# A change to a kernel

A Trainium2 kernel in Tile for eight cores. Each change is traced through the code before it is run; then its result is given, and at the end why.

## The inputs

From the reference program:

~~~python
D_MODEL = 1024
BATCH = 1
SEQ = 512
DEPTH = 2
N_MIXERS = 2
N_CONV_LAYERS = (DEPTH + 1) // 2
N_SGU_LAYERS = DEPTH // 2
CONV_WIDTH = 3
SGU_WIDTH = 2 * D_MODEL
SGU_HEADS = 8
SGU_HEAD_DIM = SGU_WIDTH // SGU_HEADS
CHUNK = 128
N_EXPERTS = 16
N_GROUPS = 4
EXPERTS_PER_GROUP = N_EXPERTS // N_GROUPS
TOP_K = 2
EXPERT_FF = D_MODEL // 2
DEEPNORM_ALPHA = (2 * DEPTH) ** 0.25
DEEPNORM_BETA = (8 * DEPTH) ** -0.25
LN_EPS = 1e-5
kernel_name = 'hybrid_conv_sgu_grouped_moe_deepnorm'
_drawn_inputs = setup_float32
def setup_float32(seed: int = 0) -> dict:
    key = jax.random.key(0)
    ks = jax.random.split(key, 20)
    f32 = jnp.float32
    D, E, F = D_MODEL, N_EXPERTS, EXPERT_FF
    nrm = lambda k, shape, scale: jax.random.normal(k, shape, f32) * scale
    return {
        'x': nrm(ks[0], (BATCH, SEQ, D), 1.0),
        'a_w_in': nrm(ks[1], (N_CONV_LAYERS, D, 3 * D), D ** -0.5),
        'a_conv_w': nrm(ks[2], (N_CONV_LAYERS, CONV_WIDTH, D), CONV_WIDTH ** -0.5),
        'a_w_out': nrm(ks[3], (N_CONV_LAYERS, D, D), D ** -0.5 * DEEPNORM_BETA),
        'b_w_in': nrm(ks[4], (N_SGU_LAYERS, D, 2 * SGU_WIDTH), D ** -0.5),
        'b_ln_g': 1.0 + nrm(ks[5], (N_SGU_LAYERS, SGU_WIDTH), 0.02),
        'b_ln_b': nrm(ks[6], (N_SGU_LAYERS, SGU_WIDTH), 0.02),
        'b_ws': nrm(ks[7], (N_SGU_LAYERS, SGU_HEADS, CHUNK, CHUNK), CHUNK ** -0.5),
        'b_bs': 1.0 + nrm(ks[8], (N_SGU_LAYERS, SGU_HEADS, CHUNK), 0.1),
        'b_w_out': nrm(ks[9], (N_SGU_LAYERS, SGU_WIDTH, D), SGU_WIDTH ** -0.5 * DEEPNORM_BETA),
        'router_w': nrm(ks[10], (D, E), D ** -0.5),
        'router_bias': nrm(ks[11], (E,), 0.01),
        'moe_w_gate': nrm(ks[12], (DEPTH, E, D, F), D ** -0.5),
        'moe_w_up': nrm(ks[13], (DEPTH, E, D, F), D ** -0.5),
        'moe_w_down': nrm(ks[14], (DEPTH, E, F, D), F ** -0.5 * DEEPNORM_BETA),
        'ln_mix_g': 1.0 + nrm(ks[15], (DEPTH, D), 0.02),
        'ln_mix_b': nrm(ks[16], (DEPTH, D), 0.02),
        'ln_ffn_g': 1.0 + nrm(ks[17], (DEPTH, D), 0.02),
        'ln_ffn_b': nrm(ks[18], (DEPTH, D), 0.02),
    }
def setup_float32(seed=0):
    import zlib
    import numpy as np
    out = dict(_drawn_inputs(seed))
    spreads = {}
    factors = {'b_ln_g': 3.956, 'b_ln_b': 5.588}
    for name, (base, spread) in spreads.items():
        noise = np.random.default_rng([zlib.crc32(name.encode()), seed]).standard_normal(out[name].shape)
        drawn = base * np.exp(spread * noise) if base else spread * noise
        out[name] = __import__('jax').numpy.asarray(drawn.astype(out[name].dtype))
    for name, factor in factors.items():
        out[name] = (out[name] * factor).astype(out[name].dtype)
    return out
def setup_inputs():
    return {k: jnp.asarray(v).astype(jnp.bfloat16) for k, v in setup_float32(0).items()}
~~~

## The kernel

This version passes the check below. Parts that the changes do not touch are left out, as marked.

~~~python
import numpy as np
import ml_dtypes
import concourse.bass as bass
from contextlib import ExitStack, contextmanager
from concourse import mybir
F32 = mybir.dt.float32
I32 = mybir.dt.int32
BF = mybir.dt.bfloat16
ALU = mybir.AluOpType
ACT = mybir.ActivationFunctionType
AX = mybir.AxisListType
GROUPS = [list(range(8))]
ALPHA = 4.0 ** 0.25
EPS = 1e-5
C = 112
ROUNDS = (512 + C - 1) // C - 1
PIECES = ((0, 256), (256, 384), (384, 512))
def input_shard_spec():
    a = ("core_a", "core_b", "hbm")
    return {
        "a_conv_w": (None, None, a),
        "b_ln_g": (None, a),
        "b_ln_b": (None, a),
        "b_ws": (None, a, None, None),
        "b_bs": (None, a, None),
        "moe_w_gate": (None, a, None, None),
        "moe_w_up": (None, a, None, None),
        "moe_w_down": (None, a, None, None),
    }
def const_table():
    t = np.zeros((128, 4 * 128), np.float32)
    p = np.arange(128)
    t[p, p] = 1.0
    t[:, 128:256] = (p[:, None] < p[None, :])
    t[:, 256:384] = ((p[:, None] % 64) == (p[None, :] % 64)) / 1024.0
    t[:, 384:512] = p[None, :] + 1.0
    return t.astype(ml_dtypes.bfloat16)
def sel_table():
    t = np.zeros((16, 8, 128), np.float32)
    for v in range(8):
        for h in range(2):
            t[2 * v + h, v, h * 64:(h + 1) * 64] = 1.0
    return t.reshape(16, 1024).astype(ml_dtypes.bfloat16)
def kernel(tc, ins, outs):
    nc = tc.nc
    V, S, PE, G = nc.vector, nc.scalar, nc.tensor, nc.gpsimd
# ... lines 47 to 49 left out
    def after(inst, on, why="order"):
        tc.add_manual_dep(inst.ins, on.ins.name,
                          mybir.DependencyInfo(mybir.DependencyClass.Sync, mybir.DependencyReason.DATA), reason=why)
        return inst
    def follows(inst, on):
        tc.add_manual_dep(inst.ins, on.ins.name,
                          mybir.DependencyInfo(mybir.DependencyClass.NoSync, mybir.DependencyReason.DATA), reason="issue order")
    with ExitStack() as st:
        cp = st.enter_context(tc.sbuf_pool(name="consts", bufs=1))
        wk = st.enter_context(tc.sbuf_pool(name="work", bufs=1))
        sm = st.enter_context(tc.sbuf_pool(name="small", bufs=2))
        pp = st.enter_context(tc.psum_pool(name="ps", bufs=1))
        pw_ = st.enter_context(tc.psum_pool(name="warm", bufs=1))
        def bank(dt=F32, tag="bank"):
            n = 512 if dt == F32 else 1024
            return pp.tile([128, n], dt, tag=tag, name="bank", bufs=4 if tag == "bank" else 3)
        scr = pw_.tile([128, 512], F32, name="scr")
        filler = cp.tile([128, 512], BF, name="filler")
        V.memset(filler[:], 0.0)
        def warm(n, on=None):
            for i in range(n):
                m = PE.matmul(scr[:], lhsT=filler[:, 0:128], rhs=filler[:], start=True, stop=True)
                if on is not None:
                    after(m, on)
        def pulse(on, n=448):
            after(PE.matmul(scr[:, 0:n], lhsT=filler[:, 0:128], rhs=filler[:, 0:n], start=True, stop=True), on)
            return on
        dum = cp.tile([1, 1], F32, name="dum")
        def preload(func, src):
            S.activation(out=dum[:], in_=src, func=func)
        cst = cp.tile([128, 512], BF, name="cst")
        nc.scalar.dma_start(out=cst[:], in_=table[:])
        pid = nc.sync.partition_id()
        every = [cp.tile([128, 4, 512], BF, name=f"every{h}") for h in range(2)]
        ga = cp.tile([128, 4, 2], F32, name="ga")
        gA = cp.tile([128, 8, 64], BF, name="gA")
        x2T = [cp.tile([128, 2, 2, 512], BF, name=f"x2T{f}", tag=f"x2{f}") for f in range(2)]
        xr = [cp.tile([128, 2, 1024], BF, name=f"xr{j}", tag=f"rv{j}") for j in range(2)]
        w_in = cp.tile([128, 3, 8, 128], BF, name="w_in")
        wv = ins["a_w_in"][0].rearrange("(k p) (g c) -> g p k c", p=128, g=3)
        def load_x(j, eng):
            eng.dma_start(out=xr[j // 2][:, j % 2], in_=ins["x"][0, j * 128:(j + 1) * 128, :])
        def load_win(g, k0, k1):
            nc.sync.dma_start(out=w_in[:, g, k0:k1], in_=wv[g][:, k0:k1, bass.ds(pid * 128, 128)])
        load_x(0, nc.scalar)
        load_x(1, nc.scalar)
        preload(ACT.Sigmoid, filler[0:1, 0:1])
        load_win(1, 0, 8)
        load_x(2, nc.sync)
        load_x(3, nc.sync)
        load_win(2, 0, 8)
        load_win(0, 0, 4)
        load_win(0, 4, 8)
        rows = cp.tile([16, 512], BF, name="rows")
        rw = cp.tile([128, 8, 16], BF, name="rw")
        cw = cp.tile([128, 3], BF, name="cw")
        xo = cp.tile([128, 512], BF, name="xo")
        rb = cp.tile([64, 16], BF, name="rb")
        sel8 = cp.tile([16, 8, 128], BF, name="sel8")
        with nc.allow_non_contiguous_dma(reason="small vectors"):
            nc.gpsimd.dma_start(out=cw[:], in_=ins["a_conv_w"][0].rearrange("w c -> c w"))
            nc.gpsimd.dma_start(out=sel8[:].rearrange("p a b -> p (a b)"), in_=stable[:])
            for n, nm in enumerate(("ln_mix_g", "ln_mix_b", "ln_ffn_g", "ln_ffn_b")):
                nc.gpsimd.dma_start(out=rows[n * 4:(n + 1) * 4], in_=ins[nm].rearrange("l (h f) -> (l h) f", h=2))
            nc.sync.dma_start(out=rw[:], in_=ins["router_w"].rearrange("(k p) e -> p k e", p=128))
            nc.gpsimd.dma_start(out=rb[:], in_=ins["router_bias"].rearrange("(o e) -> o e", o=1).broadcast_to([64, 16]))
        wsr = cp.tile([128, 128], BF, name="wsr")
        grow = cp.tile([128, 256], BF, name="grow")
        bb = cp.tile([2, 256], BF, name="bb")
        sb2 = cp.tile([2, 4, 128], BF, name="sb2")
        V.memset(bb[:], 1.0)
        with nc.allow_non_contiguous_dma(reason="small vectors"):
            nc.scalar.dma_start(out=wsr[:], in_=ins["b_ws"][0, 0])
            nc.scalar.dma_start(out=sb2[1:2], in_=ins["b_bs"][0, 0:1, :].unsqueeze(1).broadcast_to([1, 4, 128]))
        for h in range(2):
            nc.sync.dma_start(out=xo[h * 64:(h + 1) * 64], in_=ins["x"][0][bass.ds(pid * 64, 64), h * 512:(h + 1) * 512])
        w_out = [cp.tile([128, 4, 1024], BF, name=f"w_out{q}", tag=f"so{q + 2}") for q in range(2)]
        wov = ins["a_w_out"][0].rearrange("(k p) d -> p k d", p=128)
        nc.sync.dma_start(out=w_out[0][:], in_=wov[:, 0:4])
        nc.sync.dma_start(out=w_out[1][:, 0:2], in_=wov[:, 4:6])
        nc.sync.dma_start(out=w_out[1][:, 2:4], in_=wov[:, 6:8])
        def load(t, src, on=None):
            d = nc.sync.dma_start(out=t, in_=src)
            return after(d, on) if on is not None else d
        wg, wu, wd = {}, {}, {}
        def load_gu(l, e, on):
            wg[l, e] = cp.tile([128, 8, 512], BF, name=f"wg{l}{e}", tag=f"wg{e}")
            wu[l, e] = cp.tile([128, 8, 512], BF, name=f"wu{l}{e}", tag=f"wu{e}")
            load(wg[l, e][:], ins["moe_w_gate"][l, e].rearrange("(k p) f -> p k f", p=128), on)
            load(wu[l, e][:], ins["moe_w_up"][l, e].rearrange("(k p) f -> p k f", p=128), on)
        def load_d(l, e, on):
            wd[l, e] = cp.tile([128, 4, 1024], BF, name=f"wd{l}{e}", tag=f"wd{e}")
            load(wd[l, e][:], ins["moe_w_down"][l, e].rearrange("(k p) f -> p k f", p=128), on)
        sg_in = cp.tile([128, 2, 8, 256], BF, name="sg_in")
# ... lines 144 to 146 left out
        def load_sgin(on):
            for g in (1, 0):
                load(sg_in[:, g], sv[g][:, :, bass.ds(pid * 256, 256)], on)
        def load_sgout(q, on):
            sg_out[q] = cp.tile([128, 4, 1024], BF, name=f"sg_out{q}", tag=f"so{q}")
            load(sg_out[q][:], sov[:, q * 4:(q + 1) * 4], on)
        with nc.allow_non_contiguous_dma(reason="small vectors"):
            nc.sync.dma_start(out=grow[:], in_=ins["b_ln_g"][0:1, :].broadcast_to([128, 256]))
            nc.sync.dma_start(out=bb[0:1], in_=ins["b_ln_b"][0:1, :])
        idb = cst[:, 0:128]
        ub = cst[:, 128:256]
        iota1 = cst[:, 384:384 + C]
        ones = cp.tile([128, 128], BF, name="ones")
        V.memset(ones[:], 1.0)
        warm(5)
        idf = cp.tile([128, 128], F32, name="idf")
        V.tensor_copy(idf[:], idb)
        pair = cp.tile([128, 128], F32, name="pair")
        V.tensor_copy(pair[:], cst[:, 256:384])
        cwf = cp.tile([128, 3], F32, name="cwf")
        V.tensor_copy(cwf[:], cw[:])
        dg = cp.tile([128, 3, 128], BF, name="dg")
# ... lines 169 to 171 left out
        ida = cp.tile([128, 2, 128], BF, name="ida")
        V.tensor_scalar(out=ida[:, 0], in0=idf[:], scalar1=a_hi, scalar2=None, op0=ALU.mult)
        V.tensor_scalar(out=ida[:, 1], in0=idf[:], scalar1=ALPHA - a_hi, scalar2=None, op0=ALU.mult)
        mhalf = cp.tile([128, 4], F32, name="mhalf")
        V.memset(mhalf[:], -0.5)
        onef = cp.tile([128, 128], F32, name="onef")
        V.memset(onef[:], 1.0)
        w4 = cp.tile([64, 4], F32, name="w4")
        for i in range(4):
            V.memset(w4[:, i:i + 1], float(4 - i))
        tie = cp.tile([64, 4, 4, 4], F32, name="tie")
# ... lines 183 to 185 left out
        thr = cp.tile([1, ROUNDS], F32, name="thr")
        for i in range(ROUNDS):
            V.memset(thr[:, i:i + 1], float((i + 1) * C))
        box = {}
        @contextmanager
        def exchanges(**named):
            with tc.collective(replica_groups=GROUPS, shared_outs=[t[:] for t in named.values()], sems=len(named)) as cc:
                box["cc"] = cc
                box["sem"] = dict(zip(named, cc.sems))
                yield
        def send(name, whole, kind, parts):
            n = 0
            for dst, src, pat, sizes in parts:
                n += box["cc"].remote_dma_broadcast_einops(dst, src, remote_sem=box["sem"][name], sizes=sizes or None, **{kind: pat})
            box["cc"].wait_inc(box["sem"][name], n, acquire=[whole])
        lnv = {}
        def ln_head(accs, logits=None):
            r = wk.tile([128, 512], F32, name="ln_r")
            junk = wk.tile([128, 512], BF, name="ln_junk")
            n = len(accs) + 1
            pst = bank()
            s12 = sm.tile([128, 2, n], F32, name=f"ln_s{n}")
            G.memset(s12[:, 0, n - 1:n], 0.0)
            G.memset(s12[:, 1, n - 1:n], EPS * 512)
            if logits is not None:
                pl, w = logits
                yT = wk.tile([128, 4, 128], F32, name="yT")
            for i, (lo, hi, p) in enumerate(accs):
                sl = slice(lo, hi)
                V.tensor_scalar(out=r[:, sl], in0=p, scalar1=1.0, scalar2=0.0, op0=ALU.mult, op1=ALU.add,
                                accum_out=s12[:, 0, i:i + 1])
                if i < n - 2:
                    S.activation(out=junk[:, sl], in_=r[:, sl], func=ACT.Square, accum_out=s12[:, 1, i:i + 1])
                else:
                    V.scalar_tensor_tensor(out=junk[:, sl], in0=r[:, sl], scalar=1.0, in1=r[:, sl], op0=ALU.mult,
                                           op1=ALU.mult, accum_out=s12[:, 1, i:i + 1])
                if logits is not None:
                    c0, c1 = lo // 128, hi // 128
                    pt = bank()
                    for c in range(c0, c1):
                        PE.transpose(pt[:, (c - c0) * 128:(c - c0 + 1) * 128], r[:, c * 128:(c + 1) * 128], idf[:])
                    S.copy(yT[:, c0:c1].rearrange("p a b -> p (a b)"), pt[:, 0:hi - lo])
            pi = PE.matmul(pst[:, 0:2 * n], lhsT=pair[:], rhs=s12[:].rearrange("p a b -> p (a b)"), start=True, stop=True)
            if logits is not None:
                for c in range(4):
                    for h in range(2):
                        box["pl"] = m = PE.matmul(pl[0:64, 0:16], lhsT=yT[:, c, h * 64:(h + 1) * 64], rhs=w[:, h, c],
                                                  start=(c == 0 and h == 0), stop=(c == 3 and h == 1))
                        if c == h == 0:
                            tc.add_manual_dep(m.ins, pi.ins.name, mybir.DependencyInfo(
                                mybir.DependencyClass.NoSync, mybir.DependencyReason.DATA), reason="statistics first")
            return r, (pst, n)
        def ln_mid(r, pst, g, keep=0):
            pst, n = pst
            mm = sm.tile([128, 2], F32, name="ln_mm")
            mi = V.tensor_reduce(out=mm[:], in_=pst[:, 0:2 * n].rearrange("p (a b) -> p a b", a=2), axis=AX.X, op=ALU.add)
            mu = mm[:, 0:1]
            box["mi"] = mi
            if keep:
                warm(keep, mi)
            nv = sm.tile([128, 1], F32, name="ln_nv")
            V.scalar_tensor_tensor(out=nv[:], in0=mu, scalar=mu, in1=mm[:, 1:2], op0=ALU.mult,
                                   op1=ALU.subtract, reverse1=True)
            rs = sm.tile([128, 1], F32, name="ln_rs")
            G.tensor_tensor(out=rs[:], in0=nv[:], in1=mhalf[:, 0:1], op=ALU.pow)
            t = wk.tile([128, 512], F32, name="ln_t")
            box["t"] = V.scalar_tensor_tensor(out=t[:], in0=r[:], scalar=mu, in1=g, op0=ALU.subtract, op1=ALU.mult)
            return mu, rs, t
        def ln_split(t, rs, b):
            y = wk.tile([128, 512], F32, name="ln_y")
            V.scalar_tensor_tensor(out=y[:], in0=t[:], scalar=rs[:], in1=b, op0=ALU.mult, op1=ALU.add)
            hi = wk.tile([128, 512], BF, name="y_hi")
            lo = wk.tile([128, 512], BF, name="y_lo")
            S.mul(hi[:], y[:], ALPHA)
            V.scalar_tensor_tensor(out=lo[:], in0=y[:], scalar=ALPHA, in1=hi[:], op0=ALU.mult, op1=ALU.subtract)
            return ((idb, hi), (idb, lo))
        def resid_into(p, lo, hi, res):
            for i, (m, y) in enumerate(res):
                PE.matmul(p, lhsT=m, rhs=y[:, lo:hi], start=(i == 0), stop=False)
        def overflow(l, nr, pos, acc):
            with tc.If(nr > 0):
                posr = sm.tile([128, 4, 2], F32, name="posr")
                V.tensor_scalar(out=posr[:], in0=pos[:], scalar1=float(-C), scalar2=None, op0=ALU.add)
                with tc.For_i(0, nr, 1):
                    P = wk.tile([128, 4, 2, C], BF, name="P2", tag="P")
                    Pg = wk.tile([128, 4, 2, C], BF, name="Pg2", tag="vn")
                    for j in range(4):
                        for e in range(2):
                            V.tensor_scalar(out=P[:, j, e], in0=iota1, scalar1=posr[:, j, e:e + 1], scalar2=None, op0=ALU.is_equal)
                            V.tensor_scalar(out=Pg[:, j, e], in0=iota1, scalar1=posr[:, j, e:e + 1],
                                            scalar2=ga[:, j, e:e + 1], op0=ALU.is_equal, op1=ALU.mult)
                    V.tensor_scalar(out=posr[:], in0=posr[:], scalar1=float(-C), scalar2=None, op0=ALU.add)
                    xg = wk.tile([128, 8, 2 * C], BF, name="xg2", tag="xg")
                    for k2 in range(4):
                        pg = bank()
                        for kk in range(2):
                            h, c = divmod(k2 * 2 + kk, 4)
                            for j in range(4):
                                PE.matmul(pg[:, kk * 2 * C:(kk + 1) * 2 * C], lhsT=every[h][:, j, c * 128:(c + 1) * 128],
                                          rhs=P[:, j].rearrange("p e c -> p (e c)"), start=(j == 0), stop=(j == 3))
                        V.tensor_copy(xg[:, 2 * k2:2 * k2 + 2].rearrange("p a b -> p (a b)"), pg[:, 0:4 * C])
# ... lines 287 to 290 left out
                    PT = wk.tile([C, 2, 4, 128], BF, name="PT2", tag="tT")
                    V.tensor_copy(PT[:].rearrange("p a b c -> p (a b c)"), pT[0:C, :])
                    ys = []
                    for e in range(2):
                        pa, pb = bank(), bank()
                        for w, p in ((wg[l, e], pa), (wu[l, e], pb)):
                            for k in range(8):
                                PE.matmul(p[0:C], lhsT=xg[:, k, e * C:(e + 1) * C], rhs=w[:, k], start=(k == 0), stop=(k == 7))
                        sg = wk.tile([C, 512], F32, name="sg2", tag="sg", bufs=2)
                        S.activation(out=sg[:], in_=pa[0:C], func=ACT.Silu)
                        hh = wk.tile([C, 512], BF, name="hh", tag="WTr")
                        V.tensor_tensor(out=hh[:], in0=pb[0:C], in1=sg[:], op=ALU.mult)
# ... lines 303 to 305 left out
                        hT = wk.tile([128, 4, C], BF, name="hT2", tag="hT", bufs=2)
                        V.tensor_copy(hT[:].rearrange("p a b -> p (a b)"), ph[:, 0:4 * C])
                        ye = wk.tile([C, 1024], BF, name=f"ye2{e}", tag=("ln_r", "yT")[e])
# ... lines 309 to 323 left out
        uf = cp.tile([128, 128], BF, name="uf")
        V.tensor_tensor(out=uf[:], in0=ub, in1=idb, op=ALU.add)
        WT = cp.tile([128, 128], BF, name="WT")
        def spatial():
            pw = bank(BF, "cmb")
            PE.transpose(pw[:, 0:128], wsr[:], idb)
            box["WT"] = V.tensor_tensor(out=WT[:], in0=pw[:, 0:128], in1=uf[:], op=ALU.mult)
            pS = bank(tag="cmb")
            PE.matmul(pS[0:1, 0:128], lhsT=ones[:, 0:1], rhs=WT[:], start=True, stop=True)
            S.copy(sb2[0:1], pS[0:1, 0:128].unsqueeze(1).broadcast_to([1, 4, 128]))
        def moe(accs, l):
            pl = bank()
            r, pst = ln_head(accs, (pl, gW[l]))
            mu, rs, t = ln_mid(r, pst, lnv[0, l][:])
            warm(5, box["pl"])
            z = sm.tile([64, 16], F32, name="z")
            V.scalar_tensor_tensor(out=z[:], in0=wsb[:, l, 0], scalar=mu[0:64, 0:1], in1=pl[0:64, 0:16], op0=ALU.mult,
                                   op1=ALU.subtract, reverse1=True)
            V.scalar_tensor_tensor(out=z[:], in0=z[:], scalar=rs[0:64], in1=wsb[:, l, 1], op0=ALU.mult, op1=ALU.add)
            yb = wk.tile([128, 512], BF, name="yb")
            tr = wk.tile([128, 512], F32, name="ln_tr")
            S.mul(tr[:, 256:512], t[:, 256:512], rs[:])
            G.tensor_tensor(out=yb[:, 256:512], in0=tr[:, 256:512], in1=lnv[1, l][:, 256:512], op=ALU.add)
            V.scalar_tensor_tensor(out=yb[:, 0:256], in0=t[:, 0:256], scalar=rs[:], in1=lnv[1, l][:, 0:256],
                                   op0=ALU.mult, op1=ALU.add)
            def share(h):
                send(f"every{h}", every[h][:], "repeat", [(every[h][:], yb[h * 64:(h + 1) * 64], "R (q j) f -> S (R q) j f", dict(q=16, j=4))])
            share(0)
            sc = sm.tile([64, 16], F32, name="sc")
# ... lines 353 to 356 left out
            bi = sm.tile([64, 4, 4], F32, name="bi")
            bi2 = bi[:].rearrange("p a b -> p (a b)")
            pulse(V.tensor_tensor(out=bi2, in0=sc[:], in1=rbf[:], op=ALU.add))
            prs = sm.tile([64, 4, 6], F32, name="prs")
# ... lines 361 to 363 left out
            dif = sm.tile([64, 4, 4, 4], F32, name="dif")
            V.tensor_tensor(out=dif[:], in0=bi[:].unsqueeze(2).broadcast_to([64, 4, 4, 4]),
                            in1=bi[:].unsqueeze(3).broadcast_to([64, 4, 4, 4]), op=ALU.subtract)
            gs = sm.tile([64, 4], F32, name="gs")
            pulse(V.tensor_reduce(out=gs[:], in_=prs[:], axis=AX.X, op=ALU.max))
            cmp = sm.tile([64, 4, 4, 4], F32, name="cmp")
            V.tensor_tensor(out=cmp[:], in0=dif[:], in1=tie[:], op=ALU.is_gt)
            gm = sm.tile([64, 1], F32, name="gm")
            pulse(V.tensor_reduce(out=gm[:], in_=gs[:], axis=AX.X, op=ALU.max))
            rank = sm.tile([64, 4, 4], F32, name="rank")
            V.tensor_reduce(out=rank[:], in_=cmp[:], axis=AX.X, op=ALU.add)
            cand = sm.tile([64, 4], F32, name="cand")
            pulse(V.scalar_tensor_tensor(out=cand[:], in0=gs[:], scalar=gm[:], in1=w4[:], op0=ALU.is_ge, op1=ALU.mult))
            wsel = sm.tile([64, 4, 4], F32, name="wsel")
            V.scalar_tensor_tensor(out=wsel[:], in0=rank[:], scalar=1.5, in1=sc[:].rearrange("p (a b) -> p a b", a=4),
                                   op0=ALU.is_lt, op1=ALU.mult)
            cm = sm.tile([64, 1], F32, name="cm")
            pulse(V.tensor_reduce(out=cm[:], in_=cand[:], axis=AX.X, op=ALU.max))
            gsum = sm.tile([64, 4], F32, name="gsum")
# ... lines 383 to 386 left out
            gat = sm.tile([64, 16], F32, name="gat")
# ... lines 388 to 393 left out
            mk = sm.tile([128, 4, 2], BF, name="mk")
# ... lines 395 to 401 left out
            pos = wk.tile([128, 4, 2], F32, name="pos")
# ... lines 403 to 407 left out
            P = wk.tile([128, 4, 2, C], BF, name="P")
# ... lines 409 to 411 left out
            cnt = sm.tile([1, 1], F32, name="cnt")
            V.tensor_reduce(out=cnt[:], in_=pcn[0:1, 0:2], axis=AX.X, op=ALU.max)
            nrt = sm.tile([1, ROUNDS], F32, name="nrt")
            nrf = sm.tile([1, 1], F32, name="nrf")
            V.tensor_scalar(out=nrt[:], in0=thr[:], scalar1=cnt[:], scalar2=0.0, op0=ALU.is_lt, op1=ALU.add, accum_out=nrf[:])
            nri = sm.tile([1, 1], I32, name="nri")
            V.tensor_copy(nri[:], nrf[:])
            acc = [wk.tile([128, 4, 2, 256], BF, name=f"acc{f}", tag=("vt", "uT")[f]) for f in range(2)]
            for f in range(2):
                G.memset(acc[f][:], 0.0)
            gab = sm.tile([128, 4, 2], BF, name="gab")
# ... lines 423 to 429 left out
            xg = wk.tile([128, 8, 2 * C], BF, name="xg")
            def chunk(p, k, j):
                h, c = divmod(k, 4)
                PE.matmul(p, lhsT=every[h][:, j, c * 128:(c + 1) * 128], rhs=P[:, j].rearrange("p e c -> p (e c)"),
                          start=(j == 0), stop=(j == 3))
# ... lines 435 to 440 left out
            for k2 in range(2, 4):
# ... lines 442 to 446 left out
                if k2 % 2 == 0:
                    V.tensor_copy(dst, pg[:, 0:4 * C])
                else:
                    S.copy(dst, pg[:, 0:4 * C])
            pT = bank(BF)
# ... lines 452 to 454 left out
            PT = wk.tile([C, 2, 4, 128], BF, name="PT")
# ... lines 456 to 459 left out
            gsl = sm.tile([C, 2], F32, name="gsl")
# ... lines 461 to 463 left out
            for e in range(2):
# ... lines 465 to 470 left out
                sg = wk.tile([128, 512], F32, name="sg", bufs=2)
                sgi = S.activation(out=sg[:, 0:4 * C], in_=pgt[:, 0:4 * C], func=ACT.Silu)
                hT = wk.tile([128, 4, C], BF, name="hT", bufs=2)
                box["hT"] = V.tensor_tensor(out=hT[:].rearrange("p a b -> p (a b)"), in0=pup[:, 0:4 * C], in1=sg[:, 0:4 * C], op=ALU.mult)
                hTs.append(hT)
                if e == 0:
                    y = wk.tile([128, 512], F32, name="ln_y")
                    hi = wk.tile([128, 512], BF, name="y_hi")
                    lo = wk.tile([128, 512], BF, name="y_lo")
                    after(S.mul(y[:], t[:], rs[:]), sgi)
                    G.tensor_tensor(out=y[:], in0=y[:], in1=lnv[1, l][:], op=ALU.add)
                    res = ((idb, hi), (idb, lo))
                else:
                    after(S.mul(hi[:], y[:], ALPHA), sgi)
            ys = []
            for e in range(2):
                ye = wk.tile([C, 1024], BF, name="ye", bufs=2)
                for f in range(2):
# ... lines 489 to 494 left out
                    if f == 0:
                        yei = V.tensor_scalar(out=ye[:, 0:512], in0=py[0:C], scalar1=gsl[:, e:e + 1], scalar2=None, op0=ALU.mult)
                        if e == 0:
                            after(V.scalar_tensor_tensor(out=lo[:], in0=y[:], scalar=ALPHA, in1=hi[:], op0=ALU.mult,
                                                         op1=ALU.subtract), yei)
                    else:
                        S.mul(ye[:, 512:1024], py[0:C], gsl[:, e:e + 1])
                ys.append(ye)
            nr = nc.values_load(nri[0:1, 0:1], min_val=0, max_val=ROUNDS)
            overflow(l, nr, pos, acc)
            part = cp.tile([128, 4096], BF, name="part", tag="pt")
            parts = {}
            n = 0
            for f, (lo, hi) in enumerate(PIECES):
                w = hi - lo
                parts[f] = part[:, lo * 8:hi * 8].rearrange("p (j h w) -> p j h w", j=4, h=2)
                jn = 256 // w
                for j0 in range(0, 4, jn):
# ... lines 513 to 515 left out
                    for j in range(j0, j0 + jn):
                        for h in range(2):
                            q = (j - j0) * 2 * w + h * w
                            if fold:
                                PE.matmul(pc[:, q:q + w], lhsT=idb, rhs=av[:, j - j0, h], start=True, stop=False)
                            for e in range(2):
                                o = (lo // 256) * 512 + h * 256 + lo % 256
# ... lines 523 to 528 left out
                    elif fold:
                        lasti = S.copy(dst.rearrange("p a b c -> p (a b c)"), pc[:])
                    else:
                        lasti = V.tensor_tensor(out=dst, in0=pc[:].rearrange("p (a b c) -> p a b c", a=jn, b=2), in1=av, op=ALU.add)
                    n += 1
                send(f"recv{f}", recv[f][:], "rearrange",
                     [(recv[f][h * 64:(h + 1) * 64], parts[f][:, :, h], "R (S q) j f -> S (q j) R f", dict(S=8, q=16))
                      for h in range(2)])
            if l == 1:
                warm(2, pci)
            else:
                box["pas"] = [bank(tag="cmb") for _ in range(2)]
                for c in range(2):
                    after(PE.matmul(box["pas"][c][:], lhsT=bb[:, c * 128:(c + 1) * 128], rhs=sb2[:].rearrange("p a b -> p (a b)"),
                                    start=True, stop=False), pci)
                preload(ACT.Gelu, part[0:1, 4 * 2 * 384 + 768:4 * 2 * 384 + 769])
            if l == 0:
                load_sgout(1, lasti)
            accs = []
            for f, (lo, hi) in enumerate(PIECES):
                p = bank()[:, 0:hi - lo]
                resid_into(p, lo, hi, res)
                for R in range(8):
                    m = PE.matmul(p, lhsT=idb, rhs=recv[f][:, R], start=False, stop=(R == 7))
                    if "rm" in box:
                        follows(m, box["rm"])
                    box["rm"] = m
                accs.append((lo, hi, p))
            for _ in range(2):
                follows(PE.matmul(scr[:], lhsT=filler[:, 0:128], rhs=filler[:], start=True, stop=True), m)
            return accs
        def out_proj(src, w, order, res):
            accs = []
            n = len(order)
            for lo, hi in ((0, 384), (384, 512)):
                po = bank(tag="cmb")[:, 0:hi - lo]
                resid_into(po, lo, hi, res)
                for i, k in enumerate(order):
                    for h in range(2):
                        lhsT, rhs = src(k), w(k)
                        m = PE.matmul(po[h * 64:(h + 1) * 64], lhsT=lhsT, rhs=rhs[:, h * 512 + lo:h * 512 + hi],
                                      start=False, stop=(i == n - 1))
                        box["po"] = m
                        if lo == 0 and i == 0 and h == 0:
                            first = m
                accs.append((lo, hi, po))
            return accs, first
        xT = cp.tile([128, 8, 512], BF, name="xT", tag="pt")
        pbch = {}
        def seq(m):
            if "pe" in box:
                follows(m, box["pe"])
            box["pe"] = m
        def flip(j):
            px = bank(BF)
            for k in range(8):
                seq(PE.transpose(px[:, k * 128:(k + 1) * 128], xr[j // 2][:, j % 2, k * 128:(k + 1) * 128], idb))
            box["flip"] = (S.copy if j == 2 else V.tensor_copy)(xT[:, :, j * 128:(j + 1) * 128], px[:].rearrange("p (k t) -> p k t", k=8))
        def proj(g, t0=0, t1=512, k0=0, k1=8):
            if g not in pbch:
                pbch[g] = bank(tag="cmb")
            for k in range(k0, k1):
                seq(PE.matmul(pbch[g][:, t0:t1], lhsT=w_in[:, g, k], rhs=xT[:, k, t0:t1], start=(k == 0), stop=(k == 7)))
        def idle(n):
            for _ in range(n):
                seq(PE.matmul(scr[:], lhsT=filler[:, 0:128], rhs=filler[:], start=True, stop=True))
        flip(0)
        flip(1)
# ... lines 597 to 603 left out
        csb = wk.tile([128, 512], F32, name="csb", tag="sg", bufs=2)
# ... lines 605 to 607 left out
        yc = wk.tile([128, 514], BF, name="yc")
        V.memset(yc[:, 0:2], 0.0)
        V.tensor_tensor(out=yc[:, 2:514], in0=pbch[2][:], in1=csb[:], op=ALU.mult)
# ... lines 611 to 614 left out
        zsb = wk.tile([128, 512], F32, name="zsb", tag="sg", bufs=2)
        S.copy(zsb[:], pz[:])
        gT = wk.tile([128, 512], BF, name="gT")
        gTi = V.tensor_tensor(out=gT[:], in0=pbch[0][:], in1=zsb[:], op=ALU.mult)
        rva, rvb = (cp.tile([128, 8, 256], BF, name=f"recv{f}", tag=f"rv{f}") for f in range(2))
        rvb = rvb[:].rearrange("p r f -> p (r f)")
        recv = [rva] + [rvb[:, q * 1024:(q + 1) * 1024].rearrange("p (r f) -> p r f", r=8) for q in range(2)]
        ex1 = st.enter_context(ExitStack())
        ex1.enter_context(exchanges(gA=gA, every0=every[0], every1=every[1], ga=ga, recv0=recv[0], recv1=recv[1], recv2=recv[2], x2T0=x2T[0], x2T1=x2T[1]))
        send("gA", gA[:], "rearrange", [(gA[:], gT[:], "R p (S t) -> S p R t", dict(S=8, t=64))])
        def ln_vec(l, ns, on=None):
            for n in ns:
                pb = bank(tag="cmb" if l else "bank")
                m = PE.matmul(pb[:], lhsT=sel8[:, n * 2 + l], rhs=rows[:], start=True, stop=True)
                if on is not None:
                    after(m, on)
                lnv[n, l] = cp.tile([128, 512], BF, name=f"lnv{n}{l}")
                S.copy(lnv[n, l][:], pb[:])
        ln_vec(0, range(4))
        plr = bank(BF)
        for c in range(4):
            seq(PE.transpose(plr[:, c * 16:(c + 1) * 16], rows[:, c * 128:(c + 1) * 128], idb[0:16, 0:16]))
        lnc = cp.tile([128, 4, 16], F32, name="lnc")
        follows(V.tensor_copy(lnc[:].rearrange("p a b -> p (a b)"), plr[:, 0:64]), gTi)
        rwf = cp.tile([128, 2, 4, 16], F32, name="rwf")
        V.tensor_copy(rwf[:].rearrange("p a b c -> p (a b c)"), rw[:].rearrange("p a b -> p (a b)"))
        rbf = cp.tile([64, 16], F32, name="rbf")
        follows(V.tensor_copy(rbf[:], rb[:]), box["flip"])
        gW = []
        red = cp.tile([128, 2, 2, 16], F32, name="red")
        for l in range(2):
            for n in range(2):
                w = cp.tile([128, 2, 4, 16], F32, name=f"gW{l}{n}") if n == 0 else wk.tile([128, 2, 4, 16], F32, name="bWt")
# ... lines 648 to 654 left out
        spatial()
        follows(box["WT"], gTi)
        warm(4, gTi)
        accs, _ = out_proj(lambda k: gA[:, k], lambda k: w_out[k // 4][:, k % 4], list(range(8)), ((ida[:, 0], xo), (ida[:, 1], xo)))
        prd = bank()
        follows(PE.matmul(prd[0:64, 0:64], lhsT=onef[:, 0:64], rhs=red[:].rearrange("p a b c -> p (a b c)"), start=True, stop=True), box["po"])
        wsb = cp.tile([64, 2, 2, 16], F32, name="wsb")
        V.tensor_copy(wsb[:].rearrange("p a b c -> p (a b c)"), prd[0:64, 0:64])
        accs = moe(accs, 0)
        r, pst = ln_head(accs)
        mu, rs, t = ln_mid(r, pst, lnv[2, 0][:], 5)
        yb = wk.tile([128, 512], BF, name="yb")
        yTo = [wk.tile([128, 2, 2, 64], BF, name=f"yTo{f}") for f in range(2)]
        for f in range(2):
            sl = slice(f * 256, (f + 1) * 256)
            ybi = V.scalar_tensor_tensor(out=yb[:, sl], in0=t[:, sl], scalar=rs[:], in1=lnv[3, 0][:, sl], op0=ALU.mult, op1=ALU.add)
            pt = bank(BF)
            for c in range(2):
                o = f * 256 + c * 128
                PE.transpose(pt[:, c * 128:(c + 1) * 128], yb[:, o:o + 128], idb)
            cpy = S.copy if f == 0 else V.tensor_copy
            cpy(yTo[f][:].rearrange("p c h t -> p (c h t)"), pt[:, 0:256])
            send(f"x2T{f}", x2T[f][:], "repeat", [(x2T[f][:], yTo[f][:], "R p c h t -> S p c h (R t)", dict(R=8, t=64))])
        warm(5, ybi)
        ex1.close()
        sall = cp.tile([128, 8, 8], F32, name="sall")
        tA = [cp.tile([128, 8, 64], BF, name=f"tA{c}") for c in range(2)]
        ex2 = st.enter_context(ExitStack())
        ex2.enter_context(exchanges(sall=sall, tA0=tA[0], tA1=tA[1], every0=every[0], every1=every[1], ga=ga, recv0=recv[0], recv1=recv[1], recv2=recv[2]))
        res1 = ln_split(t, rs, lnv[3, 0][:])
        vt = wk.tile([128, 4, 256], F32, name="vt")
        sts = sm.tile([128, 4, 2], F32, name="sts")
        pvs = [bank() for _ in range(4)]
        for T in range(4):
            for c in range(2):
                for h in range(2):
                    pvi = PE.matmul(pvs[T][:, 0:256], lhsT=x2T[0][:, c, h, T * 128:(T + 1) * 128], rhs=sg_in[:, 1, h * 4 + c],
                              start=(c == 0 and h == 0), stop=False)
                    if T == c == h == 0:
                        load_sgout(2, pvi)
        for T in range(4):
            for c in range(2):
                for h in range(2):
                    vlast = PE.matmul(pvs[T][:, 0:256], lhsT=x2T[1][:, c, h, T * 128:(T + 1) * 128], rhs=sg_in[:, 1, h * 4 + 2 + c],
                              start=False, stop=(c == 1 and h == 1))
            S.activation(out=vt[:, T], in_=pvs[T][:, 0:256], func=ACT.Gelu, accum_out=sts[:, T, 0:1])
            junk = wk.tile([128, 256], F32, name="vjunk", tag="ln_junk")
            stsi = V.scalar_tensor_tensor(out=junk[:], in0=vt[:, T], scalar=1.0, in1=vt[:, T], op0=ALU.mult, op1=ALU.mult,
                                          accum_out=sts[:, T, 1:2])
        send("sall", sall[:], "repeat", [(sall[:], sts[:].rearrange("p a b -> p (a b)"), "R p f -> S p R f", None)])
        uT = wk.tile([128, 2, 512], F32, name="uT")
        for c in range(2):
            pu = bank(tag="cmb" if c == 0 else "bank")
            for i in range(8):
                f, cc, h = i // 4, (i // 2) % 2, i % 2
                ui = PE.matmul(pu[:], lhsT=sg_in[:, 0, h * 4 + f * 2 + cc, c * 128:(c + 1) * 128], rhs=x2T[f][:, cc, h],
                          start=(i == 0), stop=(i == 7))
                follows(ui, vlast)
            gelu = S.activation(out=uT[:, c], in_=pu[:], func=ACT.Gelu)
        stt = sm.tile([128, 4, 2], F32, name="stt")
        stti = V.tensor_reduce(out=stt[:].rearrange("p a b -> p (a b)"), in_=sall[:].rearrange("p r f -> p f r"), axis=AX.X, op=ALU.add)
        load_sgout(3, stti)
        V.tensor_scalar(out=stt[:], in0=stt[:], scalar1=1.0 / 2048, scalar2=None, op0=ALU.mult)
        vv = sm.tile([128, 4, 1], F32, name="vv")
        V.tensor_tensor(out=vv[:], in0=stt[:, :, 0:1], in1=stt[:, :, 0:1], op=ALU.mult)
        vv_i = V.scalar_tensor_tensor(out=vv[:], in0=stt[:, :, 1:2], scalar=EPS, in1=vv[:], op0=ALU.add, op1=ALU.subtract)
        vr = sm.tile([128, 4, 1], F32, name="vr")
        G.tensor_tensor(out=vr[:].rearrange("p a b -> p (a b)"), in0=vv[:].rearrange("p a b -> p (a b)"), in1=mhalf[:], op=ALU.pow)
        vn = wk.tile([128, 4, 256], BF, name="vn")
        WTr = wk.tile([128, 4, 128], BF, name="WTr")
# ... lines 725 to 727 left out
        for T in range(4):
            if T < 2:
                follows(V.tensor_scalar(out=WTr[:, T], in0=WT[:], scalar1=vr[:, T], scalar2=None, op0=ALU.mult), vni)
            else:
                follows(gelu, S.mul(WTr[:, T], WT[:], vr[:, T]))
        tT = wk.tile([128, 2, 512], BF, name="tT")
        for c in range(2):
            pa = box["pas"][c]
            for T in range(4):
                PE.matmul(pa[:, T * 128:(T + 1) * 128], lhsT=vn[:, T, c * 128:(c + 1) * 128], rhs=WTr[:, T], start=False, stop=(T == 3))
            tTi = V.tensor_tensor(out=tT[:, c], in0=pa[:], in1=uT[:, c], op=ALU.mult)
            warm(2, tTi)
            send(f"tA{c}", tA[c][:], "rearrange", [(tA[c][:], tT[:, c], "R p (S t) -> S p R t", dict(S=8, t=64))])
        preload(ACT.Sigmoid, tT[0:1, 0, 0:1])
        accs, first = out_proj(lambda k: tA[k % 2][:, k // 2], lambda k: sg_out[k // 4][:, k % 4],
                               [R * 2 + c for c in range(2) for R in range(8)], res1)
        load_gu(1, 0, first)
        accs = moe(accs, 1)
        ex2.close()
        fin = [cp.tile([128, 8, 256], BF, name=f"fin{f}", tag=f"x2{f}") for f in range(2)]
        ex3 = st.enter_context(ExitStack())
        ex3.enter_context(exchanges(fin0=fin[0], fin1=fin[1]))
        r, pst = ln_head(accs)
        mu, rs, t = ln_mid(r, pst, lnv[2, 1][:])
        yb = wk.tile([128, 512], BF, name="yb")
        for f in range(2):
            sl = slice(f * 256, (f + 1) * 256)
            V.scalar_tensor_tensor(out=yb[:, sl], in0=t[:, sl], scalar=rs[:], in1=lnv[3, 1][:, sl], op0=ALU.mult, op1=ALU.add)
            send(f"fin{f}", fin[f][:], "repeat", [(fin[f][:], yb[:, sl], "R p f -> S p R f", None)])
        ex3.close()
        ov = out[0].rearrange("(r t) (h g f) -> g h t r f", r=8, h=2, g=2)
        for f in range(2):
            for h in range(2):
                eng = nc.sync if h == 0 else nc.scalar
                eng.dma_start(out=ov[f, h], in_=fin[f][h * 64:(h + 1) * 64])
~~~

## The check

Each version is built for the chip and then run in the instruction-level simulator with its race detector on. The run must end, and the outputs must be finite and agree with the reference within bounds. A version can fail by a data race, a semaphore race, a deadlock, NaN or inf, wrong values, a read of memory that it has not written, or a refusal by the build. The simulator fills memory that was never written with NaN and refuses most reads of bytes that still belong to an earlier tile. Tile gives a tile its slot at its first write; tiles of one tag take their slots in the order in which the code first writes them, while other ready work may be reordered; a deadlock over slots is found when the kernel is built. The race detector takes semaphore waits and drains, with what follows from them, as order. Queue order serves between TensorE's matmuls and transposes, except in the row-tile case below; on another engine it does not order a compute instruction's write after an earlier compute instruction's read, whatever the distance. It also counts as data races, when nothing orders them, two engines on one PSUM bank and 32-partition quadrant, reads included; two matmuls from different row tiles of one tiling mode into one bank and quadrant; and two Pool instructions in which different Q7 cores both read or both write the same 16 partitions, the cores being counted from each operand's start partition. A wait on an engine's compute instruction covers its earlier compute instructions. Most reads of SBUF or PSUM bytes last written under another tensor's name are refused, padding included.

## Change 1, to the kernel above

~~~diff
--- before.py
+++ after.py
@@ -3,6 +3,9 @@
 import concourse.bass as bass
 from contextlib import ExitStack, contextmanager
 from concourse import mybir
+from concourse.kernels.custom_comms.operand import get_peer_info
+from concourse.libnrt import PhysicalAddress
+from concourse.replica_groups import logical_to_physical_core_id
 F32 = mybir.dt.float32
 I32 = mybir.dt.int32
 BF = mybir.dt.bfloat16
@@ -27,6 +30,10 @@
         "moe_w_up": (None, a, None, None),
         "moe_w_down": (None, a, None, None),
     }
+def chip_first(arm):
+    rank = arm.logical % 8
+    phys = logical_to_physical_core_id(arm.logical - rank, arm.node_id_4)
+    return rank, PhysicalAddress.from_phys(phys, node_id=arm.node_id_4)
 def const_table():
     t = np.zeros((128, 4 * 128), np.float32)
     p = np.arange(128)
@@ -85,7 +92,7 @@
         gA = cp.tile([128, 8, 64], BF, name="gA")
         x2T = [cp.tile([128, 2, 2, 512], BF, name=f"x2T{f}", tag=f"x2{f}") for f in range(2)]
         xr = [cp.tile([128, 2, 1024], BF, name=f"xr{j}", tag=f"rv{j}") for j in range(2)]
-        w_in = cp.tile([128, 3, 8, 128], BF, name="w_in")
+        w_in = cp.tile([128, 3, 8, 128], BF, name="w_in", tag="w_in")
         wv = ins["a_w_in"][0].rearrange("(k p) (g c) -> g p k c", p=128, g=3)
         def load_x(j, eng):
             eng.dma_start(out=xr[j // 2][:, j % 2], in_=ins["x"][0, j * 128:(j + 1) * 128, :])
@@ -235,7 +242,7 @@
                             tc.add_manual_dep(m.ins, pi.ins.name, mybir.DependencyInfo(
                                 mybir.DependencyClass.NoSync, mybir.DependencyReason.DATA), reason="statistics first")
             return r, (pst, n)
-        def ln_mid(r, pst, g, keep=0):
+        def ln_mid(r, pst, g, keep=0, root=False):
             pst, n = pst
             mm = sm.tile([128, 2], F32, name="ln_mm")
             mi = V.tensor_reduce(out=mm[:], in_=pst[:, 0:2 * n].rearrange("p (a b) -> p a b", a=2), axis=AX.X, op=ALU.add)
@@ -247,7 +254,11 @@
             V.scalar_tensor_tensor(out=nv[:], in0=mu, scalar=mu, in1=mm[:, 1:2], op0=ALU.mult,
                                    op1=ALU.subtract, reverse1=True)
             rs = sm.tile([128, 1], F32, name="ln_rs")
-            G.tensor_tensor(out=rs[:], in0=nv[:], in1=mhalf[:, 0:1], op=ALU.pow)
+            if root:
+                V.reciprocal(out=rs[:], in_=nv[:])
+                S.activation(out=rs[:], in_=rs[:], func=ACT.Sqrt)
+            else:
+                G.tensor_tensor(out=rs[:], in0=nv[:], in1=mhalf[:, 0:1], op=ALU.pow)
             t = wk.tile([128, 512], F32, name="ln_t")
             box["t"] = V.scalar_tensor_tensor(out=t[:], in0=r[:], scalar=mu, in1=g, op0=ALU.subtract, op1=ALU.mult)
             return mu, rs, t
@@ -541,7 +552,7 @@
                 for c in range(2):
                     after(PE.matmul(box["pas"][c][:], lhsT=bb[:, c * 128:(c + 1) * 128], rhs=sb2[:].rearrange("p a b -> p (a b)"),
                                     start=True, stop=False), pci)
-                preload(ACT.Gelu, part[0:1, 4 * 2 * 384 + 768:4 * 2 * 384 + 769])
+            preload(ACT.Gelu if l == 0 else ACT.Sqrt, part[0:1, 4 * 2 * 384 + 768:4 * 2 * 384 + 769])
             if l == 0:
                 load_sgout(1, lasti)
             accs = []
@@ -678,9 +689,11 @@
         warm(5, ybi)
         ex1.close()
         sall = cp.tile([128, 8, 8], F32, name="sall")
+        fin = cp.tile([128, 2, 7, 256], BF, name="fin", tag="w_in")
+        fin = [fin[:, f] for f in range(2)]
         tA = [cp.tile([128, 8, 64], BF, name=f"tA{c}") for c in range(2)]
         ex2 = st.enter_context(ExitStack())
-        ex2.enter_context(exchanges(sall=sall, tA0=tA[0], tA1=tA[1], every0=every[0], every1=every[1], ga=ga, recv0=recv[0], recv1=recv[1], recv2=recv[2]))
+        ex2.enter_context(exchanges(sall=sall, tA0=tA[0], tA1=tA[1], every0=every[0], every1=every[1], ga=ga, recv0=recv[0], recv1=recv[1], recv2=recv[2], fin0=fin[0], fin1=fin[1]))
         res1 = ln_split(t, rs, lnv[3, 0][:])
         vt = wk.tile([128, 4, 256], F32, name="vt")
         sts = sm.tile([128, 4, 2], F32, name="sts")
@@ -743,20 +756,34 @@
                                [R * 2 + c for c in range(2) for R in range(8)], res1)
         load_gu(1, 0, first)
         accs = moe(accs, 1)
-        ex2.close()
-        fin = [cp.tile([128, 8, 256], BF, name=f"fin{f}", tag=f"x2{f}") for f in range(2)]
-        ex3 = st.enter_context(ExitStack())
-        ex3.enter_context(exchanges(fin0=fin[0], fin1=fin[1]))
         r, pst = ln_head(accs)
-        mu, rs, t = ln_mid(r, pst, lnv[2, 1][:])
+        mu, rs, t = ln_mid(r, pst, lnv[2, 1][:], root=True)
         yb = wk.tile([128, 512], BF, name="yb")
         for f in range(2):
             sl = slice(f * 256, (f + 1) * 256)
             V.scalar_tensor_tensor(out=yb[:, sl], in0=t[:, sl], scalar=rs[:], in1=lnv[3, 1][:, sl], op0=ALU.mult, op1=ALU.add)
-            send(f"fin{f}", fin[f][:], "repeat", [(fin[f][:], yb[:, sl], "R p f -> S p R f", None)])
-        ex3.close()
+        cc = box["cc"]
+        for arm in tc.SwitchCoreId([mybir.EngineType.Pool], n=128):
+            rank, first = chip_first(arm)
+            if rank:
+                to = get_peer_info(arm.pa, first)
+                for f in range(2):
+                    cc.remote_dma(fin[f][:, rank - 1], yb[:, f * 256:(f + 1) * 256], remote_sem=box["sem"][f"fin{f}"],
+                                  pid=to.peer_pid, routing_id=to.peer_routing_id, dma_engine_mask=to.peer_dma_mask)
+            else:
+                n = 0
+                for q in range(1, 8):
+                    pa = PhysicalAddress.from_phys(logical_to_physical_core_id(arm.logical + q, arm.node_id_4), node_id=arm.node_id_4)
+                    n += get_peer_info(pa, first).peer_dma_mask.bit_count()
+                for f in range(2):
+                    cc.wait_inc(box["sem"][f"fin{f}"], n, acquire=[fin[f][:]])
+        ex2.close()
         ov = out[0].rearrange("(r t) (h g f) -> g h t r f", r=8, h=2, g=2)
         for f in range(2):
             for h in range(2):
                 eng = nc.sync if h == 0 else nc.scalar
-                eng.dma_start(out=ov[f, h], in_=fin[f][h * 64:(h + 1) * 64])
+                eng.dma_start(out=ov[f, h][:, 0:1], in_=yb[h * 64:(h + 1) * 64, f * 256:(f + 1) * 256].unsqueeze(1))
+        for f in range(2):
+            for h in range(2):
+                eng = nc.sync if h == 0 else nc.scalar
+                eng.dma_start(out=ov[f, h][:, 1:8], in_=fin[f][h * 64:(h + 1) * 64])
~~~

### Trace

1. The hunks in order:
 - Three imports.
 - `chip_first` returns a rank in 0..7 and the address of the chip's first core.
 - `w_in` gets the tag `w_in`.
 - `ln_mid` gets `root`, a reciprocal of `nv` into `rs` and an in-place Sqrt on `rs`.
 - The l == 1 path gains a Sqrt preload that reads `part`.
 - `fin` becomes one [128, 2, 7, 256] tile on tag `w_in`, with two views in the second exchange; semaphores `fin0` and `fin1` join that exchange.
 - The third exchange and both broadcasts go; a Pool `SwitchCoreId` sends or waits per rank; the output is stored in two parts.

2. Space and shape. `w_in` has 3*8*128 = 3072 bf16, 6144 bytes per partition. `fin` has 2*7*256 = 3584 bf16, 7168 bytes. The shared slot grows by 1024 bytes. The former `fin0` and `fin1` lived in the x2 slots, 2*2*512*2 = 4096 bytes each, which remain for `x2T`. The total cannot be formed from the printed lines, and the growth is small.

3. Can `fin` overwrite a live `w_in`? The last reads of `w_in` are in `proj`, before `gT` is sent. The second exchange is entered after `ex1.close()`, and `fin` is in its `shared_outs`. Core 0 has long finished `proj`, so a peer's final write cannot meet a pending read of the projection weights. That ordering holds.

4. The statistic. `nv` is the same positive variance plus epsilon as before, since `EPS * 512` for each of two partition halves, over 1024, gives EPS. Its reciprocal is positive and its square root is the wanted inverse deviation. The Trainium skill's ScalarE page recommends VectorE's reciprocal followed by Sqrt. Both operands are SBUF fp32, and the V to S crossing is a tracked dependency on `rs`. The table's error is tens of ULP in fp32, far below bf16 rounding of `yb`. Values are unharmed.

5. The Sqrt preload. Its source index is 4*2*384 + 768 = 3840. Piece 2 starts at 384*8 = 3072 and has strides j = 256, h = 128, so 3840 is j = 3, h = 0, column 0 of partition 0. The bytes are written before that piece's send. Their sign is not constrained: they hold an expert contribution. A core that holds neither chosen expert has zero there, and the root is zero; a core that holds one can have a negative value. Then `dum` becomes NaN. Who reads `dum`? No printed line does; it is only an activation output. This leaves a real hazard under a check of intermediate values, depending on data at one element.

6. The send arms. Rank 1 writes `fin[f][:, 0]`, rank 4 writes `fin[f][:, 3]`, rank 7 writes `fin[f][:, 6]`. Each destination is [128, 256] and each source `yb[:, f*256:(f+1)*256]` is [128, 256]. No two senders share bytes. The source is written by VectorE before the switch. The destination is on the first core alone, in SBUF, through the DMA engines, so no PSUM is involved.

7. The receive arm. For q = 1..7, rank 0 adds the bit count of that sender's mask to `n`, then waits for `n` on `fin0` and again on `fin1`. Each sender makes one transfer per semaphore with the mask from `get_peer_info(arm.pa, first)`, the same pair of arguments. With 7 senders the sums match if a transfer increments once for each engine in its mask, which the parameter suggests. Could another increment meet the wait? The names `fin0` and `fin1` are used nowhere else in the second exchange. Each wait needs the full sum, so a partial arrival cannot satisfy it. A non-first core has no wait on these, and receives nothing on them. No cycle is visible: core 0 waits for sends that do not depend on core 0's wait.

8. The first stores. `ov[f, h][:, 0:1]` is [64, 1, 256], and `yb[h*64:(h+1)*64, ...]` unsqueezed is [64, 1, 256]. On the first core that is rows 0..63, its own share. On core 3 the same line puts core 3's 64 token rows in the r = 0 place of that core's `out`. This is right for rank 0 only.

9. The second stores: `eng.dma_start(out=ov[f, h][:, 1:8], in_=fin[f][h * 64:(h + 1) * 64])`. They stand outside the switch, so all eight cores run them. Who writes `fin` on core 0? Ranks 1..7, all slots 0..6 of both halves, and the wait has `acquire=[fin[f][:]]`. So core 0 reads complete bytes.

10. Who writes `fin` on core 1? Every `remote_dma` has `pid=to.peer_pid` derived from `first`, the chip's first core. None names core 1. There is no memset and no local copy into `fin`. The same holds for cores 2 to 7. On these cores the slot's first 6144 bytes were last written by `load_win` under the name `w_in`: `fin[0]` is bytes 0..3583 and `fin[1]` bytes 3584..7167. Thus `fin[0]` reads only `w_in` bytes, and `fin[1]` reads 2560 of them plus 1024 bytes beyond, which `w_in` never filled.

11. Does some line give those bytes a writer on cores 1..7? The listing of `fin0` and `fin1` in `shared_outs` announces them as destinations; it moves no data in any printed line. Before the change each core received the broadcast, `"R p f -> S p R f"`, so the final stores were covered on every core. The change removes that delivery for seven cores and keeps the read. The check refuses most reads of bytes last written under another tensor's name, and the tail is memory never filled. Even if such a read were let through, those cores' outputs would hold weights in place of results.

12. Remaining neighbours. On Pool, the switch follows `overflow` and the accumulator memsets; its operands are DMA sources, with no Q7 core overlap. The removed pieces are the two broadcasts with their waits and the third exchange; no surviving line waits on them. `y` and other tags are unchanged. The lines left out of `moe` do not touch `fin`.

13. Weighing. The read of `fin` on cores 1 to 7 occurs on every schedule and depends on no data value. The NaN in `dum` would come earlier but depends on one element's sign, and nothing uses it. Wrong values on the non-first cores come only if the read is allowed. A pass would need the simulator to treat a shared output as written, or to ignore the other cores, with only the first core's output compared. The forecast is a refused read of `fin` in the last stores.

Verdict before the run: it reads memory that it has not written, or goes out of bounds (chance of passing: 30 in 100).

### Result

The version read memory that it had not written, or went out of bounds.

~~~text
concourse.bass_interp.WorkerFailure: Worker process crashed during simulation: 2 (exit code 1), 3 (exit code 1), 4 (exit code 1), 5 (exit code 1), 6 (exit code 1), 8 (exit code 1)
Worker 2 raised RuntimeError: Attempt to read data for sbuf tensor fin_1205 (id: 145) accessed memory that's potentially conflicting with
- w_in_127 (line 95, id: 17)
(The other workers' errors are in this exception's `raised`, and on stderr.)
~~~

## Why change 1 failed

Another version passed the same check. Against the failing version:

~~~diff
--- before.py
+++ after.py
@@ -763,7 +763,8 @@
             sl = slice(f * 256, (f + 1) * 256)
             V.scalar_tensor_tensor(out=yb[:, sl], in0=t[:, sl], scalar=rs[:], in1=lnv[3, 1][:, sl], op0=ALU.mult, op1=ALU.add)
         cc = box["cc"]
-        for arm in tc.SwitchCoreId([mybir.EngineType.Pool], n=128):
+        ov = out[0].rearrange("(r t) (h g f) -> g h t r f", r=8, h=2, g=2)
+        for arm in tc.SwitchCoreId([mybir.EngineType.Pool, mybir.EngineType.SP], n=128):
             rank, first = chip_first(arm)
             if rank:
                 to = get_peer_info(arm.pa, first)
@@ -777,13 +778,11 @@
                     n += get_peer_info(pa, first).peer_dma_mask.bit_count()
                 for f in range(2):
                     cc.wait_inc(box["sem"][f"fin{f}"], n, acquire=[fin[f][:]])
+                for f in range(2):
+                    for h in range(2):
+                        p = slice(h * 64, (h + 1) * 64)
+                        nc.sync.dma_start(out=ov[f, h][:, 0], in_=yb[p, f * 256:(f + 1) * 256])
+                for f in range(2):
+                    for h in range(2):
+                        nc.sync.dma_start(out=ov[f, h][:, 1:8], in_=fin[f][h * 64:(h + 1) * 64])
         ex2.close()
-        ov = out[0].rearrange("(r t) (h g f) -> g h t r f", r=8, h=2, g=2)
-        for f in range(2):
-            for h in range(2):
-                eng = nc.sync if h == 0 else nc.scalar
-                eng.dma_start(out=ov[f, h][:, 0:1], in_=yb[h * 64:(h + 1) * 64, f * 256:(f + 1) * 256].unsqueeze(1))
-        for f in range(2):
-            for h in range(2):
-                eng = nc.sync if h == 0 else nc.scalar
-                eng.dma_start(out=ov[f, h][:, 1:8], in_=fin[f][h * 64:(h + 1) * 64])
~~~

The final stores stand after the switch: `eng.dma_start(out=ov[f, h][:, 1:8], in_=fin[f][h * 64:(h + 1) * 64])` runs on all eight cores. Every `remote_dma` into `fin` is addressed by `to = get_peer_info(arm.pa, first)`, so only the chip's first core receives data. On the other seven nothing writes `fin`, whose slot, tag `w_in`, still holds the projection weights: 3 x 8 x 128 x 2 = 6144 bytes under a `fin` of 7168. All of `fin[0]` (3584 bytes) and 2560 bytes of `fin[1]` are `w_in` bytes. The message names this pair, `fin_1205` and `w_in_127`; the refusal rule is the check's. Worker 1 is absent from the crash list, which likely is the first core; worker 7's absence is unexplained.

The repair adds SP to `SwitchCoreId` and moves both groups of stores into the `else` arm, so only the core that owns the data stores. That is a cure: no core reads an undelivered `fin`, and the passing run shows that the other cores' stores were not needed.

On a chip (not run) the stores on seven cores would put weights in `out`. Whether that harms the result depends on whether those cores' `out` is shared or compared, which the printed text does not settle.

The trace in hindsight. The forecast was right. Step 10 decided it: no transfer names cores 1 to 7 as a destination, while step 9's stores run there; its byte counts (3584, 2560, 1024) recount correctly.

Step 7 is false in "A non-first core has no wait on these": the stores read `fin` after the join, and a dependent there waits for the largest count over the arms, to which the join pads the other arms. That is also why no hang preceded the read. Its "receives nothing" from peers stands.

Step 12's "The lines left out of `moe` do not touch `fin`" holds: those lines are unchanged, and the passing kernel before the change assigned `fin` only after both calls of `moe`. Step 5's zero-or-negative contribution rests on left-out lines. The passing version keeps the Sqrt preload, the shared slot and the count `n`, so those doubts are settled for this simulator run. It drops the misplaced `r = 0` stores of step 8.

To carry over. When a broadcast to all cores becomes a transfer to one core, check that every later read of the destination buffer also runs on that core alone, above all reads placed after the switch.
